# A change to a kernel

A Trainium2 kernel in raw Bass. Each change is traced through the code before it is run; then its result is given, and at the end why.

## The inputs

From the reference program:

~~~python
D_MODEL = 2048
BATCH = 1
SEQ = 256
DEPTH = 1
CHUNK = 64
EPS = 1e-6
S5_GROUPS = 32
S5_GROUP_DIM = 16
S5_WIDTH = S5_GROUPS * S5_GROUP_DIM
S5_STATE = 64
S5_DT_MIN = 1e-3
S5_DT_MAX = 1e-1
HG_HEADS = 6
HG_DK = 128
HG_DV = 128
HG_KEY_WIDTH = HG_HEADS * HG_DK
HG_WIDTH = HG_HEADS * HG_DV
ML_HEADS = 4
ML_DH = 192
ML_WIDTH = ML_HEADS * ML_DH
ML_CONV = 4
MIX_WIDTH = S5_WIDTH + HG_WIDTH + ML_WIDTH
N_BRANCH = 3
FFN_DIM = 5632
FFN_CONV = 3
IN_WIDTHS = (S5_WIDTH,
             HG_KEY_WIDTH, HG_KEY_WIDTH,
             HG_WIDTH, HG_WIDTH,
             ML_WIDTH, ML_WIDTH, ML_WIDTH,
             ML_HEADS, ML_HEADS,
             N_BRANCH * D_MODEL)
IN_TOTAL = 12040
_first_inputs = first_inputs
_narrow_inputs = first_inputs
MLA_HEADS = 8
Q_LORA = 512
KV_LORA = 512
QK_NOPE = 128
QK_ROPE = 64
V_DIM = 128
ROPE_THETA = 10000.0
Q_BLOCK = 128
DIL_HEADS = 8
DIL_DIM = 128
DIL_PATTERNS = ((128, 1), (512, 4), (2048, 16))
DIL_BLOCK = 64
N_BRANCH_2 = 2
def setup_inputs(seed=0):
    out = dict(first_inputs(seed))
    for name, value in second_inputs(seed + 1).items():
        if name != "x":
            out[name + "_2"] = value
    return out
def setup_inputs(seed=0):
    import zlib
    import numpy as np
    out = dict(_drawn_inputs(seed))
    spreads = {}
    factors = {'g_mix_2': 8.0,
     'b_gate_2': 8.0,
     'g_cq_2': 8.0,
     'w_uq_2': 8.0,
     'g_ckv_2': 8.0,
     'w_ukv_2': 6.286,
     'g_q_nope_2': 8.0,
     'g_q_rope_2': 8.0,
     'g_k_nope_2': 8.0,
     'g_k_rope_2': 8.0,
     'g_q_dil_2': 64.0,
     'g_k_dil_2': 64.0,
     'w_o_mla_2': 6.285,
     'g_ffn_2': 29.765}
    for name, (base, spread) in spreads.items():
        noise = np.random.default_rng([zlib.crc32(name.encode()), seed]).standard_normal(out[name].shape)
        drawn = base * np.exp(spread * noise) if base else spread * noise
        out[name] = __import__('jax').numpy.asarray(drawn.astype(out[name].dtype))
    for name, factor in factors.items():
        out[name] = (out[name] * factor).astype(out[name].dtype)
    return out
~~~

## The kernel

This version passes the check below. Parts that the changes do not touch are left out, as marked.

~~~python
from contextlib import ExitStack
import numpy as np
# ... lines 3 to 8 stand in the diff
AX = mybir.AxisListType
P = 128
T = 256
TB = T // P
D = 2048
KT = D // P
# ... lines 15 to 20 stand in the diff
HG = 6
ML = 4
ML_DH = 192
ML_TILES = 6
# ... lines 25 to 30 stand in the diff
TWO_PI = 2 * np.pi
# ... lines 32 to 45 left out
U0, CX0, F0, O0, Q0, OG0 = 0, 4, 10, 16, 22, 28
# ... lines 47 to 52 left out
class Count:
    def __init__(self, sem):
        self.sem, self.base, self.i, self.per, self.k = sem, 0, None, 0, 0
    def add(self, n=1):
        self.k += n
    def value(self):
        if self.i is None or self.per == 0:
            return self.base + self.k
        return self.i * self.per + (self.base + self.k)
    def enter(self, i, per):
        self.base, self.k, self.i, self.per = self.base + self.k, 0, i, per
    def leave(self, rounds):
# ... lines 65 to 106 stand in the diff
        w_if = sb("w_if", [P, KT, 8])
# ... lines 108 to 114 left out
        xrs = sb("xrs", [P, T])
# ... lines 116 to 132 stand in the diff
        PD = tiles(W + 18 * T, 6)
        PO = arena[:, W + 24 * T:W + 27 * T].rearrange("p (h c) -> p h c", h=HG)
# ... lines 135 to 137 left out
        SR = tiles(W, S5_STATES)
        SI = tiles(OG0 * T, S5_STATES)
# ... lines 140 to 146 stand in the diff
        QN, QR, KN = tiles(66 * T, 8), tiles(74 * T, 4), tiles(78 * T, 8)
        VM = arena[:, 86 * T:94 * T].rearrange("p (b h c) -> p b h c", b=TB, c=P)
        SQ, MS, RS = tiles(94 * T, 8), tiles(102 * T, 8), tiles(110 * T, 8)
        band = tiles(118 * T, 6)
# ... lines 151 to 156 left out
        bank = [ctx.enter_context(nc.psum_tensor(f"bank{i}", [P, 2, T], F32)) for i in range(8)]
        bank_row = [b[:].rearrange("p a t -> p (a t)") for b in bank]
# ... lines 159 to 164 stand in the diff
        hmask_landed, band_landed, x_stored = sem("hmask_landed"), sem("band_landed"), sem("x_stored")
        ones_set = sem("ones_set")
        dve_chain, act_chain = sem("dve_chain"), sem("act_chain")
        norm_squared, norm_summed = sem("norm_squared"), sem("norm_summed")
        norm_mean, norm_rooted, norm_done = sem("norm_mean"), sem("norm_rooted"), sem("norm_done")
        conv_ready, conv_act, qk_ready = sem("ml_conv_ready"), sem("ml_conv_act"), sem("ml_qk_ready")
        if_summed, rows_abs, rows_log, rows_ready, rows_thr = (sem("ml_if_summed"), sem("ml_rows_abs"),
                                                               sem("ml_rows_log"), sem("ml_rows_ready"),
# ... lines 173 to 175 left out
        ml_den, ml_rden, ml_num, ml_h = sem("ml_den"), sem("ml_rden"), sem("ml_num"), sem("ml_h")
        ml_done = sem("ml_done")
        hg_x, hg_scored, hg_taken, hg_out, hg_kept = (sem("hg_x"), sem("hg_scored"), sem("hg_taken"),
                                                      sem("hg_out"), sem("hg_kept"))
        hg_done = sem("hg_done")
        lb_arg, lb_exp = sem("hg_bound_arg"), sem("hg_bound_exp")
        s5_arg, s5_fn = sem("s5_arg"), sem("s5_function")
        s5_fed, s5_in, s5_states = sem("s5_fed"), sem("s5_input_kept"), sem("s5_states")
# ... lines 184 to 189 stand in the diff
        at_bias, at_sum = sem("at_bias"), sem("at_biased")
        block = ctx.enter_context(nc.Block())
        def v(name, n=0, rows_=P):
            c = VAT[name] + n
            return vec[0:rows_, c:c + 1]
# ... lines 195 to 199 left out
        NORMS = [
# ... lines 201 to 218 left out
            dict(src=xT, sq=hT, ms=xms, rs=xrs, groups=all_tiles(hT, KT), n=D),
# ... lines 220 to 226 stand in the diff
                s, _, before, _, _ = units.next(False)
                if not isinstance(before, int) or before > 0:
                    sp.wait_ge(consumed[s], before)
                sp.dma_start(ring[:, s, 0:cols], src).then_inc(landed[s], 16)
            def stream(src, rounds, cols=UNIT):
                with sp.Fori(0, rounds) as i:
                    units.enter(i, drained=0)
# ... lines 234 to 256 left out
            stream(t["w_out"], 4)
# ... lines 258 to 265 stand in the diff
            for j in range(3):
# ... lines 267 to 272 stand in the diff
            stream(t["w_up2"], 22)
            stream(t["w_down2"], 16, DOWN * P)
            for b in range(2):
                sp.wait_ge(down_drained[b], 1 + 2 * KT // 2)
            sp.dma_start(out, xT[:]).then_inc(x_stored, 16)
# ... lines 278 to 284 stand in the diff
            norm = [0]
            def mm(o, lhsT, rhs, first=True, last=True):
                return nc.tensor.matmul(o, lhsT, rhs, start=first, stop=last)
            def take():
                s, there, _, _, _ = units.next(False)
                pe.wait_ge(landed[s], there)
                return s
            def unit(body):
                s, there, _, _, free = units.next()
                pe.wait_ge(landed[s], there)
# ... lines 295 to 306 stand in the diff
                return last
# ... lines 308 to 313 left out
            def drained_all():
                for s, n in units.all_drained():
                    pe.wait_ge(s, n)
            def sum_squares():
# ... lines 318 to 320 left out
                for g, parts in enumerate(n["groups"]):
                    for k, (one, sq) in enumerate(parts):
                        last = mm(bank[4 + g // 2][:, g % 2], one, sq, k == 0, k == len(parts) - 1)
# ... lines 324 to 353 stand in the diff
                    last = mm(bank[7][0:ML, g], w_if[:, k, g * ML:(g + 1) * ML], hT[:, k], k == 0, k == KT - 1)
# ... lines 355 to 457 left out
            last.then_inc(consumed[s], 1)
# ... lines 459 to 463 left out
                return last
# ... lines 465 to 483 stand in the diff
            sum_squares()
            banks_back()
            def latent(src):
                def body(s):
                    for o in range(4):
                        for k in range(4):
                            c = (o * 4 + k) * P
                            last = mm(bank[s if o < 2 else 4 + s][:, o % 2], ring[:, s, c:c + P], src[:, k],
                                      k == 0, k == 3)
                    return last
# ... lines 494 to 553 left out
                return last
# ... lines 555 to 569 stand in the diff
            def link(ins):
                ins.then_inc(act_chain, 1)
                chain.add()
                act.wait_ge(act_chain, chain.value())
            def drain(body):
# ... lines 575 to 586 stand in the diff
                n = NORMS[norm[0]]
                norm[0] += 1
                if norm[0] > 1:
                    act.wait_ge(norm_done, norm[0] - 1)
# ... lines 591 to 597 left out
            def drained_all():
                for s, n in units.all_drained():
                    act.wait_ge(s, n)
# ... lines 601 to 606 stand in the diff
            act.wait_ge(s5_arg, 1)
            A(s5c[:, 7], s5c[:, 1], ACT.Exp)
            act.wait_ge(lb_arg, 1)
# ... lines 610 to 621 stand in the diff
                        return A(G[:, at + m], bank[s][:, 0], ACT.Sigmoid)
                    return A(G[:, bass.ds(m + at, 1)], bank[s][:, 0:1], ACT.Sigmoid)
                rounds(n, body)
            act.wait_ge(conv_ready, 1)
            A(CA, CA, ACT.Silu).then_inc(conv_act, 1)
# ... lines 627 to 629 left out
            for dst, scale in ((QH, 1.0), (KH, ML_DH ** -0.5)):
                s, _, _, there, _ = units.next(False)
# ... lines 632 to 665 left out
            _s, _, _, last_fed, _ = units.next(False)
# ... lines 667 to 678 left out
            s, _, _, there, _ = units.next(False)
            act.wait_ge(consumed[s], there)
# ... lines 681 to 698 stand in the diff
            square()
# ... lines 700 to 706 stand in the diff
                                     bank[s][:, :, 0:P], ACT.Copy))
            drained_all()
# ... lines 709 to 712 left out
            def two_banks(a, b):
                def body(s):
                    A(a, bank[s][:], ACT.Copy)
                    return A(b, bank[4 + s][:], ACT.Copy)
                return body
            def tokens(j):
                def body(s):
                    A(VM[:, 0, 4 * j:4 * j + 4].rearrange("p h c -> p (h c)"), bank_row[s], ACT.Copy)
                    return A(VM[:, 1, 4 * j:4 * j + 4].rearrange("p h c -> p (h c)"), bank_row[4 + s], ACT.Copy)
# ... lines 722 to 730 left out
            at = 0
# ... lines 732 to 738 left out
            for h in range(2 * HEADS):
# ... lines 740 to 754 left out
                if HEADS <= h < 2 * HEADS - 2:
                    A(BS[h % 2], band[:, 0:2], ACT.Copy, scale=SLOPES[h + 2 - HEADS]).then_inc(at_bias, 1)
# ... lines 757 to 761 left out
                    act.wait_ge(at_out, h - 1)
# ... lines 763 to 785 stand in the diff
            def link(ins):
                ins.then_inc(dve_chain, 1)
                chain.add()
                dve.wait_ge(dve_chain, chain.value())
            def stt(o, a, s, b, op0=M, op1=M, **kw):
# ... lines 791 to 796 stand in the diff
                dve.wait_ge(norm_summed, norm[0])
                G_ = len(n["groups"])
                one = n["ms"] is xms
                ms, rs = (n["ms"][:], n["rs"][:]) if one else (n["ms"], n["rs"])
# ... lines 801 to 814 left out
            def normalise(dst, src, gain):
                rs = reciprocal_root()
                for k in range(KT):
                    last = stt(dst[:, k], src[:, k], v(gain, k), rs)
                last.then_inc(norm_done, 1)
            def drained_all():
                for s, n in units.all_drained():
                    dve.wait_ge(s, n)
            def skip(n, kept=True):
                units.skip(n * RING, kept)
            V.memset(ones[:], 1.0).then_inc(ones_set, 1)
            for b in range(2):
# ... lines 827 to 836 stand in the diff
            dve.wait_ge(s5_fn, 1)
# ... lines 838 to 881 left out
            link(tt(ci, ci, den))
# ... lines 883 to 888 stand in the diff
                link(V.tensor_scalar(o, x, w[3], w[4], M, ADD))
                for j in range(1, 4):
                    last = stt(o[:, j:], x[:, 0:T - j], w[3 - j], o[:, j:], M, ADD)
# ... lines 892 to 897 stand in the diff
            link(V.tensor_scalar(rows[:, 3], bank[7][0:ML, 1], v("b_fg", 0, ML), None, ADD))
            stt(rows[:, 0], rows[:, 3], -1.0, rows[:, 3], M, MAX).then_inc(rows_abs, 1)
# ... lines 900 to 938 left out
            rs = reciprocal_root()
# ... lines 940 to 984 left out
            rs = reciprocal_root()
# ... lines 986 to 1021 left out
            s, _, _, there, _ = units.next(False)
            dve.wait_ge(consumed[s], there)
# ... lines 1024 to 1026 left out
            last.then_inc(s5_pre, 1)
# ... lines 1028 to 1041 stand in the diff
                    chain.enter(i, per)
                    body(i)
                units.leave(n)
                chain.leave(n)
            def gated(parts):
# ... lines 1047 to 1054 stand in the diff
                            x = bank[b + s][:, half:half + 1]
                            gate = g[:, bass.ds(n + at, 1)]
                            if m == 0:
                                link(tt(o, gate, x))
                            else:
                                link(tt(tmp, gate, x))
                                last = tt(o, o, tmp, ADD)
                                if m < len(parts) - 1:
                                    link(last)
                        last.then_inc(drained[s], 1)
# ... lines 1065 to 1091 stand in the diff
                        def w(c):
                            return vec[:, bass.ds(n * 4 + (VAT["ffn_conv"] + c), 1)]
                        link(V.tensor_scalar(o, x, w(2), w(3), M, ADD))
                        link(stt(o[:, 1:], x[:, 0:T - 1], w(1), o[:, 1:], M, ADD))
                        stt(o[:, 2:], x[:, 0:T - 2], w(0), o[:, 2:], M, ADD).then_inc(drained[s], 1)
                    dve.wait_ge(drained[s], free + 1)
                    pairs.add()
# ... lines 1099 to 1112 stand in the diff
            drained_all()
            for src, gain in ((CQ, "g_cq"), (CKV, "g_ckv")):
                rs = reciprocal_root()
                for k in range(4):
                    last = stt(src[:, k], src[:, k], v(gain, k), rs[:, 0])
                last.then_inc(norm_done, 1)
# ... lines 1119 to 1130 left out
            def heads(x, gain):
                rs = reciprocal_root()
# ... lines 1133 to 1135 left out
            rs = reciprocal_root()
# ... lines 1137 to 1145 left out
            rs = reciprocal_root()
# ... lines 1147 to 1155 left out
            for h in range(2 * HEADS):
# ... lines 1157 to 1175 left out
                for b in range(TB):
# ... lines 1177 to 1196 stand in the diff
    from concourse.bass_utils import run_bass_kernel_spmd as _run
# ... lines 1198 to 1215 left out
def host_layout(g):
    a = {}
    w = g["w_in"][0]
    at = np.cumsum([0, 512, 768, 768, 768, 768, 768, 768, 768, 4, 4])
# ... lines 1220 to 1225 left out
        for n, (_, lo, hi, e) in enumerate(PIECES[h]):
# ... lines 1227 to 1259 left out
    def put(name, cols, rows=P):
# ... lines 1261 to 1311 left out
    band = np.zeros((P, 6, T), np.float32)
    band[:, 0:2] = away.reshape(2, P, T).transpose(1, 0, 2)
    band[:, 2:4] = cover.reshape(2, P, T).transpose(1, 0, 2)
    band[:, 4] = np.tile(np.cos(ang), (4, 1))
    band[:, 5] = np.tile(np.sin(ang), (4, 1))
    a["band"] = band
    return a
~~~

## The check

Each version is built for the chip and then run in the instruction-level simulator with its race detector on. The run must end, and the outputs must be finite and agree with the reference within bounds. A version can fail by a data race, a semaphore race, a deadlock, NaN or inf, wrong values, a read of memory that it has not written, or a refusal by the build. The simulator fills memory that was never written with NaN and refuses most reads of bytes that still belong to an earlier tile. The race detector takes semaphore waits and drains, with what follows from them, as order. Queue order serves between TensorE's matmuls and transposes, except in the row-tile case below; on another engine it does not order a compute instruction's write after an earlier compute instruction's read, whatever the distance. It also counts as data races, when nothing orders them, two engines on one PSUM bank and 32-partition quadrant, reads included; two matmuls from different row tiles of one tiling mode into one bank and quadrant; and two Pool instructions in which different Q7 cores both read or both write the same 16 partitions, the cores being counted from each operand's start partition. A wait on an engine's compute instruction covers its earlier compute instructions. Most reads of SBUF or PSUM bytes last written under another tensor's name are refused, padding included.

## Change 1, to the kernel above

~~~diff
--- before.py
+++ after.py
@@ -3,6 +3,7 @@
 import concourse.bass as bass
 from concourse import mybir
 F32 = mybir.dt.float32
+R32 = mybir.dt.float32r
 I32 = mybir.dt.int32
 ALU = mybir.AluOpType
 ACT = mybir.ActivationFunctionType
@@ -15,6 +16,7 @@
 EPS = 1e-6
 RING = 4
 UNIT = KT * P
+AHEAD = 2
 S5_TILES = 4
 S5_STATES = 16
 S5_STEPS = 8
@@ -25,6 +27,7 @@
 FF = 5632
 FF_TILES = FF // P
 DOWN = FF_TILES // 4
+SPLIT_UP = 34
 HEADS = 8
 SLOPES = [2.0 ** -(h + 1) for h in range(HEADS)]
 MASKED = -1e30
@@ -65,42 +68,48 @@
         assert self.k == self.per, (self.k, self.per)
         self.base, self.k, self.i, self.per = self.base + self.per * rounds, 0, None, 0
 class Units:
-    def __init__(self, landed, consumed, drained):
+    def __init__(self, landed, rounded, lowered, consumed, drained):
         self.pos = 0
-        self.landed = [Count(s) for s in landed]
-        self.consumed = [Count(s) for s in consumed]
-        self.drained = [Count(s) for s in drained]
-    def next(self, drained=True):
+        self.landed, self.rounded, self.lowered, self.consumed, self.drained = (
+            [Count(s) for s in sems] for sems in (landed, rounded, lowered, consumed, drained))
+    def next(self, drained=True, split=False):
         s = self.pos % RING
         self.pos += 1
         self.landed[s].add(16)
         before, free = self.consumed[s].value(), self.drained[s].value()
         self.consumed[s].add()
+        if split:
+            self.rounded[s].add()
+            self.lowered[s].add()
         if drained:
             self.drained[s].add()
         return s, self.landed[s].value(), before, self.consumed[s].value(), free
-    def enter(self, i, turns=1, drained=1):
-        for c in self.landed:
-            c.enter(i, 16 * turns)
-        for c in self.consumed:
-            c.enter(i, turns)
-        for c in self.drained:
-            c.enter(i, turns * drained)
+    def enter(self, i, turns=1, drained=1, split=0):
+        self.turns = turns
+        for counts, per in ((self.landed, 16), (self.rounded, split), (self.lowered, split),
+                            (self.consumed, 1), (self.drained, drained)):
+            for c in counts:
+                c.enter(i, per * turns)
     def leave(self, n):
-        for c in self.landed + self.consumed + self.drained:
+        self.pos += (n - 1) * self.turns * RING
+        for c in self.landed + self.rounded + self.lowered + self.consumed + self.drained:
             c.leave(n)
-    def skip(self, n, drained=True):
+    def skip(self, n, drained=True, split=False):
         for _ in range(n):
-            self.next(drained)
+            self.next(drained, split)
     def all_drained(self):
         return [(c.sem, c.value()) for c in self.drained]
 def build(nc, t, out):
     with ExitStack() as ctx:
         def sb(name, shape, dt=F32):
             return ctx.enter_context(nc.sbuf_tensor(name, shape, dt))
+        def alias(name, base, shape, at=0):
+            return nc.alloc_sbuf_tensor_at(name, shape, R32, offset=base + at * T * 4)
         ring = sb("ring", [P, RING, UNIT])
+        ring_base = nc.sbuf_base - RING * UNIT * 4
         xT = sb("xT", [P, KT, T])
         hT = sb("hT", [P, KT, T])
+        hT_base = nc.sbuf_base - KT * T * 4
         vec = sb("vec", [P, VCOLS])
         cst = sb("cst", [P, 5, P])
         sel = sb("sel", [ML, ML, P])
@@ -116,17 +125,28 @@
         xtmp = sb("xtmp", [P, T])
         ARENA = nc.sbuf_bytes_remaining // 4 // 16 * 16
         arena = sb("arena", [P, ARENA])
+        arena_base = nc.sbuf_base - ARENA * 4
         def tiles(at, n):
             assert at + n * T <= ARENA, (at + n * T, ARENA)
             return arena[:, at:at + n * T].rearrange("p (k t) -> p k t", t=T)
+        w_low = alias("w_low", ring_base, [P, RING, UNIT])
+        w_high = alias("w_high", arena_base, [P, RING, UNIT], 94)
+        h_low = alias("h_low", hT_base, [P, KT, T])
+        mix_high, mix_low = (alias(f"mix_{n}", arena_base, [P, KT, T], a) for n, a in (("high", 46), ("low", 62)))
+        in2_high, in2_low = (alias(f"in2_{n}", arena_base, [P, KT, T], a) for n, a in (("high", 34), ("low", 50)))
+        out_high = alias("out_high", arena_base, [P, KT, T], 28)
+        out2_high = alias("out2_high", arena_base, [P, KT, T], 18)
+        up_high = alias("up_high", arena_base, [P, KT, T], 78)
+        acts_low = alias("acts_low", arena_base, [P, FF_TILES, T], 0)
+        acts_high = alias("acts_high", arena_base, [P, FF_TILES, T], 44)
         MT = tiles(0, M_TILES)
         VN = arena[:, 34 * T:46 * T].rearrange("p (b h c) -> p b h c", b=TB, c=P)
         G = tiles(46 * T, 48)
         W = 94 * T
-        CA, QH, KH = tiles(W, 6), tiles(W + 6 * T, 6), tiles(W + 12 * T, 6)
+        CA, QH, KH = tiles(78 * T, 6), tiles(W + 6 * T, 6), tiles(W + 12 * T, 6)
         rows = arena[0:ML, W + 18 * T:W + 24 * T].rearrange("p (k t) -> p k t", t=T)
         MB, TH = tiles(W + 24 * T, 4), tiles(W + 28 * T, 4)
-        PM = arena[:, W:W + 6 * T].rearrange("p (h c) -> p h c", h=ML)
+        PM = arena[:, 78 * T:84 * T].rearrange("p (h c) -> p h c", h=ML)
         HH, MSQ, MMS, MRS = CA, QH, KH[:, 0:4], MB
         HK, HPR, HX1 = tiles(W, 6), tiles(W + 6 * T, 6), tiles(W + 12 * T, 6)
         HX0, HF, HQ = MT[:, CX0:CX0 + 6], MT[:, F0:F0 + 6], MT[:, Q0:Q0 + 6]
@@ -140,7 +160,7 @@
         pads = arena[:, W + 16 * T:W + 22 * T].rearrange("p (n c) -> p n c", n=4)
         GA = tiles(W + 24 * T, 4)
         ACTS = tiles(0, FF_TILES)
-        cv = tiles(46 * T, 8)
+        cv = tiles(126 * T, 4)
         P2 = tiles(0, 26)
         VD = arena[:, 26 * T:34 * T].rearrange("p (b h c) -> p b h c", b=TB, c=P)
         G2 = tiles(34 * T, 32)
@@ -159,6 +179,8 @@
         def sem(name):
             return ctx.enter_context(nc.semaphore(name))
         landed = [sem(f"unit_landed{s}") for s in range(RING)]
+        rounded = [sem(f"unit_rounded{s}") for s in range(RING)]
+        lowered = [sem(f"unit_lowered{s}") for s in range(RING)]
         consumed = [sem(f"unit_consumed{s}") for s in range(RING)]
         drained = [sem(f"bank_drained{s}") for s in range(RING)]
         x_landed, vec_landed, cst_landed = sem("x_landed"), sem("vec_landed"), sem("cst_landed")
@@ -184,6 +206,10 @@
         s5_pre, s5_gelu = sem("s5_pre"), sem("s5_gelu")
         s5_gate, s5_done = sem("s5_gate"), sem("s5_done")
         silu_pair, ff_done = sem("silu_pair"), sem("ff_act_done")
+        h_scaled, h_rounded = sem("h_scaled"), sem("h_rounded")
+        h_lowered_pool, h_lowered_vector = sem("h_lowered_by_pool"), sem("h_lowered_by_vector")
+        merged_rounded, merged_lowered = sem("merged_rounded"), sem("merged_lowered")
+        acts_rounded, acts_lowered = sem("acts_rounded"), sem("acts_lowered")
         down_drained = [sem(f"down_drained{b}") for b in range(2)]
         at_scored, at_max, at_exp, at_p = sem("at_scored"), sem("at_max"), sem("at_exp"), sem("at_p")
         at_turned, at_pt, at_out, at_kept = sem("at_turned"), sem("at_pt"), sem("at_out"), sem("at_kept")
@@ -220,7 +246,7 @@
         ]
         @block.sync
         def _(sp):
-            units = Units(landed, consumed, drained)
+            units = Units(landed, rounded, lowered, consumed, drained)
             sp.dma_start(xT[:], t["xT"]).then_inc(x_landed, 16)
             sp.dma_start(vec[:], t["vec"]).then_inc(vec_landed, 16)
             def load(src, cols=UNIT):
@@ -258,8 +284,6 @@
             stream(t["w_up"], 22)
             stream(t["w_down"], 16, DOWN * P)
             stream(t["w_in2"][0:24], 6)
-            sp.wait_ge(norm_done, 6)
-            sp.dma_start(band, t["band"]).then_inc(band_landed, 16)
             for j in (24, 25):
                 load(t["w_in2"][j])
             stream(t["w_in2"][26:34], 2)
@@ -267,6 +291,7 @@
                 load(t["w_uq"][j])
             for j in range(4):
                 load(t["w_ukv"][j])
+            sp.dma_start(band, t["band"]).then_inc(band_landed, 16)
             stream(t["w_in2"][34:66], 8)
             stream(t["w_mix2"], 4)
             stream(t["w_o2"], 4)
@@ -278,7 +303,7 @@
             sp.wait_ge(x_stored, 16)
         @block.tensor
         def _(pe):
-            units = Units(landed, consumed, drained)
+            units = Units(landed, rounded, lowered, consumed, drained)
             down_free = [Count(s) for s in down_drained]
             for c in down_free:
                 c.base = 1
@@ -295,12 +320,51 @@
                 if not isinstance(free, int) or free > 0:
                     pe.wait_ge(drained[s], free)
                 body(s).then_inc(consumed[s], 1)
+            def unit_split(body):
+                s, _, _, _, free = units.next(split=True)
+                pe.wait_ge(lowered[s], units.lowered[s].value())
+                if not isinstance(free, int) or free > 0:
+                    pe.wait_ge(drained[s], free)
+                body(s).then_inc(consumed[s], 1)
             def rounds(n, body):
                 with pe.Fori(0, n) as i:
                     units.enter(i)
                     for j in range(RING):
                         unit(body)
                 units.leave(n)
+            def rounds_split(n, body):
+                with pe.Fori(0, n) as i:
+                    units.enter(i, split=1)
+                    for j in range(RING):
+                        unit_split(body)
+                units.leave(n)
+            def mm3(o, s, c, high, low, first, last):
+                c = slice(c * P, (c + 1) * P)
+                mm(o, w_high[:, s, c], high, first, False)
+                mm(o, w_high[:, s, c], low, False, False)
+                return mm(o, w_low[:, s, c], high, False, last)
+            def project_split(high, low, waits=None):
+                def body(s):
+                    for k in range(KT):
+                        if waits:
+                            waits(k)
+                        last = mm3(bank[s][:, 0], s, k, high[:, k], low[:, k], k == 0, k == KT - 1)
+                    return last
+                return body
+            splits = [0]
+            def after_norm(high, low):
+                n = splits[0]
+                splits[0] += 1
+                def waits(k):
+                    if k == 0:
+                        pe.wait_ge(h_lowered_pool, 2 * n + 1)
+                    if k == 4:
+                        pe.wait_ge(h_lowered_pool, 2 * n + 2)
+                    if k == 8:
+                        pe.wait_ge(h_lowered_vector, 2 * n + 1)
+                    if k == 12:
+                        pe.wait_ge(h_lowered_vector, 2 * n + 2)
+                unit_split(project_split(high, low, waits))
             def project(s):
                 for k in range(KT):
                     last = mm(bank[s][:, 0], ring[:, s, k * P:(k + 1) * P], hT[:, k], k == 0, k == KT - 1)
@@ -324,30 +388,35 @@
                 last.then_inc(norm_summed, 1)
             def banks_back():
                 pe.wait_ge(norm_mean, norm[0])
-            def down():
+            def down(acts_before):
+                pe.wait_ge(acts_lowered, acts_before + SPLIT_UP)
                 with pe.Fori(0, 8) as i:
-                    units.enter(i, turns=2, drained=0)
+                    units.enter(i, turns=2, drained=0, split=1)
                     for c in down_free:
                         c.enter(i, 1)
                     for b in range(2):
                         pe.wait_ge(down_drained[b], down_free[b].value())
                         down_free[b].add()
                         for q in range(4):
-                            s = take()
+                            s, _, _, _, _ = units.next(False, split=True)
+                            pe.wait_ge(lowered[s], units.lowered[s].value())
                             for k in range(DOWN):
-                                last = mm(bank[4 + b][:, 0], ring[:, s, k * P:(k + 1) * P], ACTS[:, q * DOWN + k],
-                                          q == 0 and k == 0, q == 3 and k == DOWN - 1)
+                                n = q * DOWN + k
+                                if n == SPLIT_UP:
+                                    pe.wait_ge(acts_lowered, acts_before + SPLIT_UP + 1)
+                                last = mm3(bank[4 + b][:, 0], s, k, acts_high[:, n], acts_low[:, n],
+                                           n == 0, n == FF_TILES - 1)
                             last.then_inc(consumed[s], 1)
                 units.leave(8)
                 for c in down_free:
                     c.leave(8)
             pe.wait_ge(ones_set, 1)
             sum_squares()
-            pe.wait_ge(norm_done, 1)
-            for j in range(10):
-                unit(project)
+            after_norm(mix_high, mix_low)
+            for j in range(9):
+                unit_split(project_split(mix_high, mix_low))
             rounds(3, project_tokens)
-            rounds(6, project)
+            rounds_split(6, project_split(mix_high, mix_low))
             pe.wait_ge(cst_landed, 48)
             for g in range(2):
                 for k in range(KT):
@@ -465,19 +534,20 @@
             pe.wait_ge(s5_done, 1)
             rounds(4, branches)
             drained_all()
-            rounds(4, project)
+            pe.wait_ge(merged_lowered, KT)
+            rounds_split(4, project_split(out_high, h_low))
             sum_squares()
-            pe.wait_ge(norm_done, 4)
-            rounds(22, project)
-            pe.wait_ge(ff_done, FF_TILES)
-            down()
+            after_norm(up_high, h_low)
+            for j in range(3):
+                unit_split(project_split(up_high, h_low))
+            rounds_split(21, project_split(up_high, h_low))
+            down(0)
             sum_squares()
             banks_back()
             sum_squares()
-            pe.wait_ge(norm_done, 6)
-            rounds(6, project)
-            unit(project)
-            unit(project)
+            after_norm(in2_high, in2_low)
+            unit_split(project_split(in2_high, in2_low))
+            rounds_split(6, project_split(in2_high, in2_low))
             rounds(2, project_tokens)
             sum_squares()
             banks_back()
@@ -555,15 +625,18 @@
             pe.wait_ge(at_kept, 2 * HEADS)
             rounds(4, branches2)
             drained_all()
-            rounds(4, project)
+            pe.wait_ge(merged_lowered, 2 * KT)
+            rounds_split(4, project_split(out2_high, h_low))
             sum_squares()
-            pe.wait_ge(norm_done, 15)
-            rounds(22, project)
+            after_norm(up_high, h_low)
+            for j in range(3):
+                unit_split(project_split(up_high, h_low))
+            rounds_split(21, project_split(up_high, h_low))
             drained_all()
-            down()
+            down(SPLIT_UP + 1)
         @block.scalar
         def _(act):
-            units = Units(landed, consumed, drained)
+            units = Units(landed, rounded, lowered, consumed, drained)
             chain = Count(act_chain)
             norm = [0]
             A = nc.scalar.activation
@@ -575,12 +648,51 @@
                 s, _, _, there, _ = units.next()
                 act.wait_ge(consumed[s], there)
                 body(s).then_inc(drained[s], 1)
-            def rounds(n, body):
+            def rounds(n, body, split=0):
                 with act.Fori(0, n) as i:
                     units.enter(i)
+                    if split:
+                        ahead.enter(i, drained=0, split=1)
                     for j in range(RING):
+                        if split:
+                            round_weights(UNIT)
                         drain(lambda s: body(s, i * RING + j))
                 units.leave(n)
+                if split:
+                    ahead.leave(n)
+            ahead = Units(landed, rounded, lowered, consumed, drained)
+            def round_weights(cols):
+                s, there, _, _, _ = ahead.next(False, split=True)
+                act.wait_ge(landed[s], there)
+                A(w_high[:, s, 0:cols], ring[:, s, 0:cols], ACT.Copy).then_inc(rounded[s], 1)
+            def round_rounds(n, cols):
+                with act.Fori(0, n) as i:
+                    ahead.enter(i, drained=0, split=1)
+                    for j in range(RING):
+                        round_weights(cols)
+                ahead.leave(n)
+            splits = [0]
+            def round_input(high):
+                for g in range(4):
+                    act.wait_ge(h_scaled, 4 * splits[0] + g + 1)
+                    A(high[:, 4 * g:4 * g + 4], hT[:, 4 * g:4 * g + 4], ACT.Copy).then_inc(h_rounded, 1)
+                splits[0] += 1
+            merged = Count(merged_rounded)
+            def round_merged(n, high):
+                s, _, _, _, free = units.next()
+                act.wait_ge(drained[s], free + 1)
+                A(high[:, bass.ds(n, 1)], hT[:, bass.ds(n, 1)], ACT.Copy).then_inc(merged_rounded, 1)
+            def merge(high):
+                with act.Fori(0, 3) as i:
+                    units.enter(i)
+                    for j in range(RING):
+                        round_merged(i * RING + j, high)
+                units.leave(3)
+                ahead.skip(units.pos + RING - ahead.pos, False)
+                for j in range(RING):
+                    if j >= RING - AHEAD:
+                        round_weights(UNIT)
+                    round_merged(3 * RING + j, high)
             def skip(n, turns=1, kept=True):
                 units.skip(n * RING * turns, kept)
             def square():
@@ -601,6 +713,13 @@
             act.wait_ge(x_landed, 16)
             square()
             root()
+            for j in range(AHEAD):
+                round_weights(UNIT)
+            round_input(mix_high)
+            for j in range(10):
+                if j < 10 - AHEAD:
+                    round_weights(UNIT)
+                drain(lambda s: A(MT[:, U0 + j], bank[s][:, 0], ACT.Copy))
             act.wait_ge(vec_landed, 16)
             c = VAT["log_dt"]
             A(s5c[:, 0], vec[:, c:c + S5_STATES], ACT.Exp).then_inc(s5_fn, 1)
@@ -610,12 +729,19 @@
             A(lb[:, 1], lb[:, 0], ACT.Exp).then_inc(lb_exp, 1)
             A(s5c[:, 8], s5c[:, 4], ACT.Sin)
             A(s5c[:, 9], s5c[:, 6], ACT.Sin).then_inc(s5_fn, 1)
-            for j in range(10):
-                drain(lambda s: A(MT[:, U0 + j], bank[s][:, 0], ACT.Copy))
-            rounds(3, lambda s, n: A(VN[:, :, bass.ds(n, 1)].rearrange("p a b c -> p a (b c)"),
+            rounds(2, lambda s, n: A(VN[:, :, bass.ds(n, 1)].rearrange("p a b c -> p a (b c)"),
                                      bank[s][:, :, 0:P], ACT.Copy))
-            rounds(3, lambda s, n: A(MT[:, bass.ds(n + F0, 1)], bank[s][:, 0:1], ACT.Sigmoid))
-            rounds(3, lambda s, n: A(MT[:, bass.ds(n + Q0, 1)], bank[s][:, 0:1], ACT.Silu))
+            ahead.skip(12, False)
+            for j in range(RING):
+                if j >= RING - AHEAD:
+                    round_weights(UNIT)
+                drain(lambda s: A(VN[:, :, 2 * RING + j], bank[s][:, :, 0:P], ACT.Copy))
+            rounds(3, lambda s, n: A(MT[:, bass.ds(n + F0, 1)], bank[s][:, 0:1], ACT.Sigmoid), split=1)
+            rounds(2, lambda s, n: A(MT[:, bass.ds(n + Q0, 1)], bank[s][:, 0:1], ACT.Silu), split=1)
+            for j in range(RING):
+                if j < AHEAD:
+                    round_weights(UNIT)
+                drain(lambda s: A(MT[:, Q0 + 2 * RING + j], bank[s][:, 0], ACT.Silu))
             def gates(at, n):
                 def body(s, m):
                     if isinstance(m, int):
@@ -681,18 +807,49 @@
             for f in range(S5_TILES):
                 last = A(MT[:, U0 + f], bank[4 + f // 2][:, f % 2], ACT.Sigmoid, bias=v("b_glu", f))
             last.then_inc(s5_gate, 1)
-            skip(8)
+            merge(out_high)
+            round_rounds(4, UNIT)
+            skip(4)
             drained_all()
             square()
             root()
-            with act.Fori(0, 22) as i:
-                units.enter(i)
+            round_input(up_high)
+            acts = Count(ff_done)
+            def round_act(n):
+                A(acts_high[:, bass.ds(n, 1)], ACTS[:, bass.ds(n, 1)], ACT.Copy).then_inc(acts_rounded, 1)
+            def conv_round(i, cols, split):
                 for j in range(2):
                     s, _, _, _, free = units.next()
-                    units.next()
+                    round_weights(cols[2 * j])
                     act.wait_ge(drained[s], free + 1)
                     A(cv[:, 2 * j], cv[:, 2 * j], ACT.Silu).then_inc(silu_pair, 1)
-            units.leave(22)
+                    units.next()
+                    round_weights(cols[2 * j + 1])
+                    acts.add()
+                    if split:
+                        act.wait_ge(ff_done, acts.value())
+                        round_act(i * 2 + j)
+            def conv_rounds(first, n, split):
+                with act.Fori(0, n) as i:
+                    units.enter(i)
+                    ahead.enter(i, drained=0, split=1)
+                    acts.enter(i, 2)
+                    conv_round(i + first if first else i, [UNIT] * RING, split)
+                units.leave(n)
+                ahead.leave(n)
+                acts.leave(n)
+            def last_acts():
+                A(acts_high[:, SPLIT_UP:], ACTS[:, SPLIT_UP:], ACT.Copy).then_inc(acts_rounded, 1)
+            conv_rounds(0, SPLIT_UP // 2, True)
+            conv_rounds(SPLIT_UP // 2, 21 - SPLIT_UP // 2, False)
+            conv_round(21, [UNIT] * 2 + [DOWN * P] * 2, False)
+            act.wait_ge(ff_done, FF_TILES)
+            last_acts()
+            round_rounds(15, DOWN * P)
+            for j in range(2):
+                round_weights(DOWN * P)
+            for j in range(AHEAD):
+                round_weights(UNIT)
             skip(16, kept=False)
             for b in range(2):
                 act.wait_ge(down_drained[b], 1 + KT // 2)
@@ -700,7 +857,8 @@
             root()
             square()
             root()
-            rounds(6, lambda s, n: A(P2[:, bass.ds(n, 1)], bank[s][:, 0:1], ACT.Copy))
+            round_input(in2_high)
+            rounds(6, lambda s, n: A(P2[:, bass.ds(n, 1)], bank[s][:, 0:1], ACT.Copy), split=1)
             for j in (24, 25):
                 drain(lambda s: A(P2[:, j], bank[s][:, 0], ACT.Copy))
             rounds(2, lambda s, n: A(VD[:, :, bass.ds(n, 1)].rearrange("p a b c -> p a (b c)"),
@@ -763,23 +921,44 @@
                 A(p, bank[6][:], ACT.Copy).then_inc(at_pt, 1)
                 act.wait_ge(at_out, h + 1)
                 A((OA if h < HEADS else QD)[:, h % HEADS], bank[7][:, 0], ACT.Copy).then_inc(at_kept, 1)
-            skip(8)
+            merge(out2_high)
+            round_rounds(4, UNIT)
+            skip(4)
             drained_all()
             square()
             root()
-            with act.Fori(0, 22) as i:
-                units.enter(i)
+            round_input(up_high)
+            def gate_round(i, cols, split):
                 for j in range(2):
                     s, _, _, there, _ = units.next()
                     su, _, _, _, used = units.next()
+                    round_weights(cols[2 * j])
                     act.wait_ge(consumed[s], there)
                     act.wait_ge(drained[su], used)
                     A(cv[:, 2 * j], bank[s][:, 0], ACT.Silu).then_inc(drained[s], 1)
-            units.leave(22)
+                    round_weights(cols[2 * j + 1])
+                    if split:
+                        act.wait_ge(drained[su], used + 1)
+                        round_act(i * 2 + j)
+            def gate_rounds(first, n, split):
+                with act.Fori(0, n) as i:
+                    units.enter(i)
+                    ahead.enter(i, drained=0, split=1)
+                    gate_round(i + first if first else i, [UNIT] * RING, split)
+                units.leave(n)
+                ahead.leave(n)
+            gate_rounds(0, SPLIT_UP // 2, True)
+            gate_rounds(SPLIT_UP // 2, 21 - SPLIT_UP // 2, False)
+            gate_round(21, [UNIT] * 2 + [DOWN * P] * 2, False)
+            drained_all()
+            last_acts()
+            round_rounds(15, DOWN * P)
+            for j in range(2):
+                round_weights(DOWN * P)
         @block.vector
         def _(dve):
             V = nc.vector
-            units = Units(landed, consumed, drained)
+            units = Units(landed, rounded, lowered, consumed, drained)
             chain = Count(dve_chain)
             norm = [0]
             M, ADD, SUB, MAX, MIN = ALU.mult, ALU.add, ALU.subtract, ALU.max, ALU.min
@@ -791,6 +970,35 @@
                 return V.scalar_tensor_tensor(out=o, in0=a, scalar=s, in1=b, op0=op0, op1=op1, **kw)
             def tt(o, a, b, op=M):
                 return V.tensor_tensor(o, a, b, op)
+            ahead = Units(landed, rounded, lowered, consumed, drained)
+            def lower_weights(cols):
+                s, _, _, _, _ = ahead.next(False, split=True)
+                dve.wait_ge(rounded[s], ahead.rounded[s].value())
+                tt(w_low[:, s, 0:cols], ring[:, s, 0:cols], w_high[:, s, 0:cols].bitcast(F32), SUB)\
+                    .then_inc(lowered[s], 1)
+            def lower_rounds(n, cols):
+                with dve.Fori(0, n) as i:
+                    ahead.enter(i, drained=0, split=1)
+                    for j in range(RING):
+                        lower_weights(cols)
+                ahead.leave(n)
+            splits = [0]
+            def normalise_split(gain, high, low):
+                rs = reciprocal_root()
+                for k in range(KT):
+                    last = stt(hT[:, k], xT[:, k], v(gain, k), rs)
+                    if k % 4 == 3:
+                        last.then_inc(h_scaled, 1)
+                if splits[0] == 0:
+                    lower_weights(UNIT)
+                for g in (2, 3):
+                    c = slice(4 * g, 4 * g + 4)
+                    dve.wait_ge(h_rounded, 4 * splits[0] + g + 1)
+                    last = tt(low[:, c], hT[:, c], high[:, c].bitcast(F32), SUB)
+                    last.then_inc(h_lowered_vector, 1)
+                dve.wait_ge(h_lowered_pool, 2 * splits[0] + 2)
+                splits[0] += 1
+                V.tensor_copy(xtmp[:, 0:1], rs[:, 0:1]).then_inc(norm_done, 1)
             def reciprocal_root():
                 n = NORMS[norm[0]]
                 norm[0] += 1
@@ -827,10 +1035,9 @@
                 V.memset(small[:, b], 0.0).then_inc(down_drained[b], 1)
             dve.wait_ge(vec_landed, 16)
             dve.wait_ge(x_landed, 16)
-            rs = reciprocal_root()
-            for k in range(KT):
-                last = stt(hT[:, k], xT[:, k], v("mix_norm", k), rs)
-            last.then_inc(norm_done, 1)
+            normalise_split("mix_norm", mix_high, mix_low)
+            for j in range(9):
+                lower_weights(UNIT)
             c = VAT["lam_re"]
             lr, li = vec[:, c:c + S5_STATES], vec[:, c + S5_STATES:c + 2 * S5_STATES]
             dt_, e_, th, kk, r1, kc, r2, mag, sn, cs, den, cr, ci, nci, t1, am1 = (s5c[:, j] for j in range(16))
@@ -883,6 +1090,7 @@
             link(V.tensor_scalar(nci, ci, -1.0, None, M))
             units.skip(10)
             drained_all()
+            ahead.skip(12, False)
             for k in range(ML_TILES):
                 x, o = MT[:, CX0 + k], CA[:, k]
                 w = [v("ml_conv", 5 * k + j) for j in range(5)]
@@ -892,6 +1100,7 @@
                     if k < ML_TILES - 1 or j < 3:
                         link(last)
             last.then_inc(conv_ready, 1)
+            lower_rounds(6, UNIT)
             skip(9)
             dve.wait_ge(if_summed, 1)
             link(V.tensor_scalar(rows[:, 2], bank[7][0:ML, 0], v("b_ig", 0, ML), None, ADD))
@@ -1028,14 +1237,17 @@
             units.next(False)
             dve.wait_ge(s5_gate, 1)
             tt(MT[:, U0:U0 + 4], MT[:, U0:U0 + 4], GA).then_inc(s5_done, 1)
-            def rounds(n, body):
+            def rounds_split(n, body):
                 with dve.Fori(0, n) as i:
                     units.enter(i)
+                    ahead.enter(i, drained=0, split=1)
                     for j in range(RING):
                         s, _, _, there, _ = units.next()
+                        lower_weights(UNIT)
                         dve.wait_ge(consumed[s], there)
                         body(s, i * RING + j).then_inc(drained[s], 1)
                 units.leave(n)
+                ahead.leave(n)
             def looped(n, per, body):
                 with dve.Fori(0, n) as i:
                     units.enter(i)
@@ -1047,8 +1259,10 @@
                 def body(i):
                     for j in range(RING):
                         s, _, _, there, _ = units.next()
+                        if i is None and j >= RING - AHEAD:
+                            lower_weights(UNIT)
                         dve.wait_ge(consumed[s], there)
-                        n = i * RING + j
+                        n = (3 if i is None else i) * RING + j
                         o = hT[:, bass.ds(n, 1)]
                         tmp = xtmp[:].rearrange("p (k t) -> p k t", k=1)
                         for m, (g, at, b, half) in enumerate(parts):
@@ -1065,27 +1279,39 @@
                 return body
             def add_residual(s, n):
                 return tt(xT[:, bass.ds(n, 1)], xT[:, bass.ds(n, 1)], bank[s][:, 0:1], ADD)
-            def down():
-                with dve.Fori(0, 8) as i:
-                    units.enter(i, turns=2, drained=0)
+            def down(after):
+                def turn(i, cols):
                     for b in range(2):
                         for q in range(4):
                             s, _, _, there, _ = units.next(False)
+                            if cols[4 * b + q]:
+                                lower_weights(cols[4 * b + q])
                         dve.wait_ge(consumed[s], there)
                         n = i * 2 + b
                         tt(xT[:, bass.ds(n, 1)], xT[:, bass.ds(n, 1)], bank[4 + b][:, 0:1], ADD)\
                             .then_inc(down_drained[b], 1)
-                units.leave(8)
-            looped(4, 4 * 4, gated([(G, 0, 0, 0), (G, 16, 0, 1), (G, 32, 4, 0)]))
-            rounds(4, add_residual)
+                with dve.Fori(0, 7) as i:
+                    units.enter(i, turns=2, drained=0)
+                    ahead.enter(i, turns=2, drained=0, split=1)
+                    turn(i, [DOWN * P] * 8)
+                units.leave(7)
+                ahead.leave(7)
+                turn(7, [DOWN * P] * 6 + [after] * AHEAD)
+            def merge(parts):
+                body = gated(parts)
+                looped(3, (2 * len(parts) - 2) * RING, body)
+                ahead.skip(units.pos + RING - ahead.pos, False)
+                body(None)
+            merge([(G, 0, 0, 0), (G, 16, 0, 1), (G, 32, 4, 0)])
+            rounds_split(4, add_residual)
             drained_all()
-            normalise(hT, xT, "ffn_norm")
+            normalise_split("ffn_norm", up_high, h_low)
             pairs = Count(silu_pair)
-            def conv_pairs(i):
-                pairs.enter(i, 2)
+            def conv_pairs(i, cols):
                 for j in range(2):
                     for half in range(2):
                         s, _, _, there, free = units.next()
+                        lower_weights(cols[2 * j + half])
                         dve.wait_ge(consumed[s], there)
                         n = i * RING + (2 * j + half)
                         o, x = cv[:, 2 * j + half], bank[s][:, 0]
@@ -1099,14 +1325,24 @@
                     dve.wait_ge(silu_pair, pairs.value())
                     tt(ACTS[:, bass.ds(i * 2 + j, 1)], cv[:, 2 * j:2 * j + 1], cv[:, 2 * j + 1:2 * j + 2])\
                         .then_inc(ff_done, 1)
-            looped(22, 8, conv_pairs)
-            pairs.leave(22)
-            down()
+            with dve.Fori(0, 21) as i:
+                units.enter(i)
+                ahead.enter(i, drained=0, split=1)
+                chain.enter(i, 8)
+                pairs.enter(i, 2)
+                conv_pairs(i, [UNIT] * RING)
+            units.leave(21)
+            ahead.leave(21)
+            chain.leave(21)
+            pairs.leave(21)
+            conv_pairs(21, [UNIT] * 2 + [DOWN * P] * 2)
+            down(UNIT)
             for b in range(2):
                 dve.wait_ge(down_drained[b], 1 + KT // 2)
             normalise(xT, xT, "final_norm")
             dve.wait_ge(norm_done, 5)
-            normalise(hT, xT, "g_mix")
+            normalise_split("g_mix", in2_high, in2_low)
+            lower_rounds(6, UNIT)
             skip(6)
             units.skip(2)
             skip(2)
@@ -1177,20 +1413,65 @@
                     last = V.tensor_scalar(e[:, b], e[:, b], m[:, 4 + b:5 + b], None, M)
                 last.then_inc(at_p, 1)
             skip(5)
-            looped(4, 4 * 2, gated([(G2, 0, 0, 0), (G2, 16, 0, 1)]))
-            rounds(4, add_residual)
+            merge([(G2, 0, 0, 0), (G2, 16, 0, 1)])
+            rounds_split(4, add_residual)
             drained_all()
-            normalise(hT, xT, "g_ffn")
-            with dve.Fori(0, 22) as i:
-                units.enter(i)
+            normalise_split("g_ffn", up_high, h_low)
+            def gate_pairs(i, cols):
                 for j in range(2):
+                    lower_weights(cols[2 * j])
+                    lower_weights(cols[2 * j + 1])
                     sg, _, _, _, gate_free = units.next()
                     s, _, _, there, _ = units.next()
                     dve.wait_ge(consumed[s], there)
                     dve.wait_ge(drained[sg], gate_free + 1)
                     tt(ACTS[:, bass.ds(i * 2 + j, 1)], cv[:, 2 * j:2 * j + 1], bank[s][:, 0:1]).then_inc(drained[s], 1)
-            units.leave(22)
-            down()
+            with dve.Fori(0, 21) as i:
+                units.enter(i)
+                ahead.enter(i, drained=0, split=1)
+                gate_pairs(i, [UNIT] * RING)
+            units.leave(21)
+            ahead.leave(21)
+            gate_pairs(21, [UNIT] * 2 + [DOWN * P] * 2)
+            down(0)
+        @block.gpsimd
+        def _(pool):
+            splits, merged, acts = [0], Count(merged_rounded), Count(acts_rounded)
+            def lower(low, whole, high):
+                return nc.gpsimd.tensor_tensor(low, whole, high.bitcast(F32), ALU.subtract)
+            def lower_input(high, low):
+                for g in range(2):
+                    c = slice(4 * g, 4 * g + 4)
+                    pool.wait_ge(h_rounded, 4 * splits[0] + g + 1)
+                    lower(low[:, c], hT[:, c], high[:, c]).then_inc(h_lowered_pool, 1)
+                splits[0] += 1
+            def lower_merged(high):
+                with pool.Fori(0, KT) as i:
+                    merged.enter(i, 1)
+                    merged.add()
+                    pool.wait_ge(merged_rounded, merged.value())
+                    c = bass.ds(i, 1)
+                    lower(h_low[:, c], hT[:, c], high[:, c]).then_inc(merged_lowered, 1)
+                merged.leave(KT)
+            def lower_acts():
+                with pool.Fori(0, SPLIT_UP) as i:
+                    acts.enter(i, 1)
+                    acts.add()
+                    pool.wait_ge(acts_rounded, acts.value())
+                    c = bass.ds(i, 1)
+                    lower(acts_low[:, c], ACTS[:, c], acts_high[:, c]).then_inc(acts_lowered, 1)
+                acts.leave(SPLIT_UP)
+                acts.add()
+                pool.wait_ge(acts_rounded, acts.value())
+                lower(acts_low[:, SPLIT_UP:], ACTS[:, SPLIT_UP:], acts_high[:, SPLIT_UP:]).then_inc(acts_lowered, 1)
+            lower_input(mix_high, mix_low)
+            lower_merged(out_high)
+            lower_input(up_high, h_low)
+            lower_acts()
+            lower_input(in2_high, in2_low)
+            lower_merged(out2_high)
+            lower_input(up_high, h_low)
+            lower_acts()
 _OUT = (P, KT, T)
 def kernel(**inputs):
     import concourse.bacc as _bacc
~~~

### Trace

1. The hunks in order.
 - Constants: R32, AHEAD=2, SPLIT_UP=34.
 - `Units` gains rounded/lowered counts, and `leave` advances `pos`.
 - Aliases: w_low on ring, w_high on arena 94T..126T, h_low on hT, mix 46T..78T, in2 34T..66T, out_high 28T..44T, out2_high 18T..34T, up_high 78T..94T, acts_low 0..44T, acts_high 44T..88T.
 - CA and PM move to 78T; cv moves to 126T..130T. New semaphores are added.
 - SP: band load moves after `w_ukv`, and its `norm_done` wait goes.
 - PE: `mm3` with three float32r matmuls, `unit_split`, `after_norm`, split `down`.
 - ACT: rounds weights, inputs, merged tiles and activations.
 - DVE: lowers weights and half of each input. Pool: lowers the other half, merged tiles and activations.

2. Is the slot protocol closed? SP waits `consumed[s]`, then DMAs `ring[:, s]`. ACT waits `landed[s]`, writes `w_high[:, s]`, increments `rounded[s]`. DVE waits `rounded[s]`, reads ring and w_high, writes `w_low[:, s]` on the ring's own bytes, increments `lowered[s]`. PE waits `lowered[s]`, reads both, increments `consumed[s]`. The next DMA follows that, so ACT's next overwrite of w_high follows all readers. Each increment of the three compute semaphores follows the wait on the previous one. One DMA per slot is in flight, which fits the Trainium skill's DMA page: only the full 16 means landed.

3. First input section. PE: 1+9 split, 12 token, 24 split units, 46 in all. ACT `ahead`: units 0,1, then eight more (2..9), `skip(12)` to 22, units 22,23, `rounds(3)` 24..35, `rounds(2)` 36..43, then 44,45. DVE: 1+9, skip 12, `lower_rounds(6)` = 24. All three agree at 46. Middle trip: rounding unit 30 needs its landing, hence consumed 26; ACT has drained 27 by then. No cycle. DVE's conv needs only the first ten drained before `lower_rounds`, and ACT drains those before its s5 functions.

4. Norm handshake. `h_scaled` rises at k=3,7,11,15; ACT waits 4n+g+1; Pool takes g=0,1 and DVE g=2,3. PE waits 2n+1 and 2n+2 on each of two semaphores for n=0..3, and Pool's list has four `lower_input` calls. Counts match. For h_low over hT, ACT's read of the group ends before `h_rounded`, so the in-place subtraction is ordered. The write of `xtmp[:, 0:1]` after earlier DVE reads of xtmp is a same-engine write after read, which queue order would not cover. The wait on `h_lowered_pool` depends on `h_scaled` from DVE itself, so those reads are complete.

5. Does hT survive for the token projections? The mix and in2 calls use separate low buffers, so hT keeps its name and values. PE has waited `h_lowered_vector` 2n+2, which covers all 16 `stt` writes. Where h_low overwrites hT, the next user, if any, is a square that writes hT first. No stale-name read appears.

6. Merge. ACT's `units.pos + RING - ahead.pos` needs pos right after loops; `leave` adds (n-1)*turns*RING to the one traced turn, giving n turns. Three looped turns plus four unrolled units give 16. The last two round and lower split units 0,1, which need consumed on branch units 12,13; both were merged by then. DVE's chain per turn is (2·3-2)·4=16, as before, and 8 for two parts. Then 16 more units run on each side, ending two into `w_up`. Pool waits merged i+1; PE waits 16, then 32.

7. FFN counts. PE does 1+3+84=88 up units. ACT starts two ahead: 17·4+4·4=84, then two UNIT and two DOWN*P columns, hence 88 up and 2 down. Then 60+2 gives 64 down units, and the first pass rounds 2 of in2. DVE: 84+2 up and 2 down; `down` 7·8+6=62, then `[after] * AHEAD`. These agree. In the second pass `lower_weights(0)` would run if unguarded; `if cols[4 * b + q]` stops it.

8. Is there a cycle in a pair? ACT rounds m+2, waits gate m drained, does Silu, rounds m+3, waits `ff_done`. DVE lowers m+2, drains m, lowers m+3, drains m+1, waits Silu, multiplies. Each wait points backwards. In the second FFN, DVE lowers m+2 and m+3 first; ACT reaches m+3 after needing consumed m and the previous `drained[su]`. That also proceeds.

9. up_high against acts_high: tile 34 of acts_high starts at 44T+34T=78T, exactly where up_high begins. Tiles 0..33 are written during the up projection and end at 78T. The rest waits for `ff_done` 44, or `drained_all` in the second pass, both after all up matmuls. PE waits `acts_lowered` +34, and at n==34 waits for +35. The second pass passes 35 as its base, matching Pool's 35 increments.

10. Region 94T..126T. While w_high serves the first 46 units, the conv writes CA at 78T, just above mix_low's end; `QH`, `KH` and rows come after those units. Band at 118T overlaps w_high slot 3. Eight token units, three `w_uq` and four `w_ukv` loads precede it; the last SP wait is consumption of `w_uq` 2, long after in2 unit 25. The removed `norm_done` wait is thus replaced by a stronger chain. The band does not gate PE's consumption of that unit on any printed line.

11. Other lifetimes. out_high covers OG0 and later tiles, which SI already reuses for S5, finished before `s5_gate`. G at 78T overlaps the new CA; the lines placing the later gates and the ML output are left out. OA's place is left out too. The arena assertion for 130T cannot be totalled, because VCOLS and several sizes are left out.

12. Operand legality. All matmul operands in `mm3` are float32r, written as such by ACT, DVE or Pool. Pool touches only SBUF. Banks 4 and 5 in `down` follow the DVE mean read through `h_lowered`. Three high/low products drop only low times low, so values should hold.

13. Weighing: no printed line leaves an access unordered, a count adrift or a wait unmet. The riskiest new access is ACT's late write of acts_high over up_high, closed by `act.wait_ge(ff_done, FF_TILES)` and by `drained_all()` before `last_acts()`. The residual risk lies in left-out placements and arena size. The forecast is a pass.

Verdict before the run: it passes the check (chance of passing: 73 in 100).

### Result

The version passed the check.

## Why change 1 passed

A near version failed with a data race:

~~~text
RaceCondition: Single-core race (core 0)
READ(ring) without proper synchronization with prior op WRITE(ring) that updates unit_landed1 to 480, but this READ only waited on unit_landed1 >= 464. The prior op is SDMA packets on HWDGE queue of SP (qSPDynamicHW) engines 0,1,2,3,4,5,6,7,8,9,10,11,12,13,14,15 (#123 on engine 0).
Prior Instruction I-300 :  SP DMACopy out=[dt.float32@ring_set+2048:[[8192, 128], [1, 2048]], R64[SP_bcreg0_lo:SP_bcreg0_hi]] in=[dt.float32@in_w_out_set:R[SP_tmp_298][[2048, 128], [1, 2048]], R64[SP_bcreg0_lo:SP_bcreg0_hi]] queue=qSPDynamicHW mode=Copy oob_is_err=True cce_op=AluOpType.bypass single_packet=False ant_dge_precooked=True  update:S[unit_landed1]+=16
[cut]
~~~

From that version to this one:

~~~diff
--- before.py
+++ after.py
@@ -86,4 +86,5 @@
         return s, self.landed[s].value(), before, self.consumed[s].value(), free
     def enter(self, i, turns=1, drained=1, split=0):
+        self.turns = turns
         for counts, per in ((self.landed, 16), (self.rounded, split), (self.lowered, split),
                             (self.consumed, 1), (self.drained, drained)):
@@ -91,4 +92,5 @@
                 c.enter(i, per * turns)
     def leave(self, n):
+        self.pos += (n - 1) * self.turns * RING
         for c in self.landed + self.rounded + self.lowered + self.consumed + self.drained:
             c.leave(n)
~~~

The easiest place to break is `ahead.skip(units.pos + RING - ahead.pos, False)` in `merge`. It moves the second counter over units that ACT does not round, so the `landed` values it waits for depend on `pos` being true after loops. A loop body is traced once, so `next` advances `pos` by one turn only. `self.pos += (n - 1) * self.turns * RING` in `leave` adds the other turns, and `self.turns = turns` covers the two-turn loops.

The near version differs only in lacking these two lines. There `units.pos` and `ahead.pos` each lose the turns of their own loops, not the same number, so the skip is wrong. Slots stay right, because a lost turn is a multiple of `RING`. The landed count goes low.

The message fits: a READ of `ring` waited for `unit_landed1 >= 464` while the w_out DMA raises it to 480, one increment of 16 short. The reader is cut; likely it is ACT's `round_weights`, since the skip leaves `rounded` and `lowered` alone and the split paths of DVE and PE wait on those. The skip itself is short by more than one increment. At the first `merge` the printed loops alone lose 24 units from `units.pos` and 12 from `ahead.pos`, so the skip lacks at least three increments per slot, and left-out gate loops can add to that. The 464 is then likely the count of the branch unit that held the slot before, which ACT's wait on `drained` covers.

The deciding rule comes from the message and the check: a read must be ordered after its write, by a wait for that write's count, by a drain that covers the write, or by what follows from another wait or drain; a wait for an earlier count does not do it. The Trainium skill's DMA page agrees, since only the full increment means all data landed.

The trace in hindsight. Step 6 decided it: it asked whether `pos` is right after loops and closed it with the `(n-1)*turns*RING` that `leave` adds, the very lines the near version lacks. Step 3's 46 and step 7's 88 and 64 recount correctly. Step 11 rested partly on left-out lines: the later gates, the place of OA, the S5 order and the arena size. The pass settles those doubts for the build and the simulator; a chip run is not run.

To carry over. When a second counter runs ahead of the first and is resynchronised by a position difference, check that the position counts every loop turn, not the one traced body, and recompute the DMA wait values that follow.
